# A change to a kernel

A Trainium2 kernel in Tile for eight cores. Each change is traced through the code before it is run; then its result is given, and at the end why.

## The inputs

From the reference program:

~~~python
D_MODEL = 1024
BATCH = 1
SEQ = 512
DEPTH = 2
N_ATTN_HEADS = 8
HEAD_DIM = D_MODEL // 16
ATTN_DIM = N_ATTN_HEADS * HEAD_DIM
Q_BLOCK = 128
FORGET_BIAS_MEAN = 3.0
POOL_WINDOWS = (2, 4, 8, 16)
N_POOL_GROUPS = len(POOL_WINDOWS)
POOL_GROUP_DIM = D_MODEL // 8
POOL_DIM = N_POOL_GROUPS * POOL_GROUP_DIM
EVEN_IN_DIM = 3 * ATTN_DIM + N_ATTN_HEADS + POOL_DIM
EVEN_MIX_DIM = ATTN_DIM + POOL_DIM
CONV_DIM = D_MODEL
CONV_WIDTH = 31
D_FF = 2816
FFN_CONV_WIDTH = 3
EPS = 1e-6
N_EVEN = (DEPTH + 1) // 2
N_ODD = DEPTH // 2
kernel_name = "fox_pool_conformer_convffn_hybrid"
_drawn_inputs = setup_float32
def setup_float32(seed: int = 0) -> dict:
    key = jax.random.key(0)
    ks = jax.random.split(key, 24)
    nrm = lambda k, shape, s: jax.random.normal(k, shape, jnp.float32) * s
    d = D_MODEL
    return {
        "x": nrm(ks[0], (BATCH, SEQ, d), 1.0),
        "even_norm_g": 1.0 + nrm(ks[1], (N_EVEN, d), 0.05),
        "even_w_in": nrm(ks[2], (N_EVEN, d, EVEN_IN_DIM), d ** -0.5),
        "even_b_f": FORGET_BIAS_MEAN + nrm(ks[3], (N_EVEN, N_ATTN_HEADS), 0.5),
        "even_q_norm_g": 1.0 + nrm(ks[4], (N_EVEN, HEAD_DIM), 0.05),
        "even_k_norm_g": 1.0 + nrm(ks[5], (N_EVEN, HEAD_DIM), 0.05),
        "even_w_pool": nrm(ks[6], (N_EVEN, N_POOL_GROUPS, POOL_GROUP_DIM, POOL_GROUP_DIM), POOL_GROUP_DIM ** -0.5),
        "even_pool_scale": 1.0 + nrm(ks[7], (N_EVEN, POOL_DIM), 0.1),
        "even_w_out": nrm(ks[8], (N_EVEN, EVEN_MIX_DIM, d), EVEN_MIX_DIM ** -0.5),
        "odd_norm_g": 1.0 + nrm(ks[9], (N_ODD, d), 0.05),
        "odd_w_pw1": nrm(ks[10], (N_ODD, d, 2 * CONV_DIM), d ** -0.5),
        "odd_dw_w": nrm(ks[11], (N_ODD, CONV_WIDTH, CONV_DIM), CONV_WIDTH ** -0.5),
        "odd_dw_b": nrm(ks[12], (N_ODD, CONV_DIM), 0.02),
        "odd_ln_g": 1.0 + nrm(ks[13], (N_ODD, CONV_DIM), 0.05),
        "odd_ln_b": nrm(ks[14], (N_ODD, CONV_DIM), 0.02),
        "odd_w_pw2": nrm(ks[15], (N_ODD, CONV_DIM, d), CONV_DIM ** -0.5),
        "ffn_norm_g": 1.0 + nrm(ks[16], (DEPTH, d), 0.05),
        "ffn_w_up": nrm(ks[17], (DEPTH, d, 2 * D_FF), d ** -0.5),
        "ffn_conv_w": nrm(ks[18], (DEPTH, FFN_CONV_WIDTH, 2 * D_FF), FFN_CONV_WIDTH ** -0.5),
        "ffn_conv_b": nrm(ks[19], (DEPTH, 2 * D_FF), 0.02),
        "ffn_w_down": nrm(ks[20], (DEPTH, D_FF, d), D_FF ** -0.5),
    }
def setup_float32(seed=0):
    import zlib
    import numpy as np
    out = dict(_drawn_inputs(seed))
    spreads = {}
    factors = {'even_q_norm_g': 6.48,
     'even_k_norm_g': 5.615,
     'odd_dw_b': 3.219,
     'odd_ln_b': 6.405,
     'ffn_conv_b': 3.261}
    for name, (base, spread) in spreads.items():
        noise = np.random.default_rng([zlib.crc32(name.encode()), seed]).standard_normal(out[name].shape)
        drawn = base * np.exp(spread * noise) if base else spread * noise
        out[name] = __import__('jax').numpy.asarray(drawn.astype(out[name].dtype))
    for name, factor in factors.items():
        out[name] = (out[name] * factor).astype(out[name].dtype)
    return out
def setup_inputs():
    return {k: jnp.asarray(v).astype(jnp.bfloat16) for k, v in setup_float32(0).items()}
~~~

## The kernel

This version passes the check below.

~~~python
import numpy as np
from concourse import mybir
import concourse.bass as bass
BF = mybir.dt.bfloat16
F32 = mybir.dt.float32
ALU = mybir.AluOpType
ACT = mybir.ActivationFunctionType
AX = mybir.AxisListType
ALL = [list(range(8))]
W8 = ("core_a", "core_b", "hbm")
D = 1024
SEQ = 512
FF = 2816
OWN = 352
MS = (128, 128, 96)
EPS = 1e-6
CHUNKS = ((0, 256), (256, 256))
def input_shard_spec():
    return {
        "even_b_f": (None, W8),
        "even_w_out": (None, None, W8),
        "odd_norm_g": (None, W8),
        "odd_dw_w": (None, None, W8),
        "odd_dw_b": (None, W8),
        "odd_ln_g": (None, W8),
        "odd_ln_b": (None, W8),
        "odd_w_pw2": (None, None, W8),
        "ffn_norm_g": (None, W8),
        "ffn_w_down": (None, W8, None),
    }
def _bands():
    t = np.arange(128)[None, :]
    s = np.arange(128)[:, None]
    rows = []
    for w in (2, 4, 8, 16):
        inside = (s <= t) & (s > t - w)
        first = inside / np.minimum(t + 1, w) - (s == t)
        later = inside / float(w) - (s == t)
        prev = ((s - 128) > t - w) / float(w)
        rows.append(np.concatenate([first, later, prev], axis=1))
    return np.concatenate(rows, axis=0).astype(np.float32)
def kernel(tc, ins, outs):
    nc = tc.nc
    V, S, G, T_ = nc.vector, nc.scalar, nc.gpsimd, nc.tensor
    idx = np.arange(128)
    tri = np.where(idx[:, None] <= idx[None, :], -1.0, 0.0)
    cmask = np.where(idx[None, :] > idx[:, None], -1e30, 0.0)
    consts = np.concatenate([np.eye(128), tri, cmask], axis=1).astype(np.float32)
    cdram = nc.inline_tensor(consts, name="consts")
    bdram = nc.inline_tensor(_bands(), name="bands")
    with tc.sbuf_pool(name="sb", bufs=1) as P, tc.sbuf_pool(name="wk", bufs=2) as WK, tc.psum_pool(name="ps", bufs=2) as PS:
        def psum(name, tag, dt=F32):
            return PS.tile([128, 512 if dt == F32 else 1024], dt, name=name, tag=tag)
        pid = nc.sync.partition_id()
        xt = P.tile([128, 4, D], BF, name="xt")
        xv = ins["x"][0].rearrange("(t p) d -> p t d", p=128)
        idf = P.tile([128, 128], F32, name="idf")
        cst = P.tile([128, 256], F32, name="cst")
        rows_g = P.tile([8, 128], BF, name="rows_g")
        S.preload_act_table_set("natural_log_exp_and_others")
        nc.scalar.dma_start(out=idf[:], in_=cdram[:, 0:128])
        for t in range(4):
            nc.scalar.dma_start(out=xt[:, t, :], in_=xv[:, t, :])
            if t == 0:
                nc.scalar.dma_start(out=rows_g[:], in_=ins["even_norm_g"][0].rearrange("(k p) -> k p", p=128))
        pid = nc.sync.partition_id()
        win = P.tile([128, 8, 257], BF, name="win")
        wv = ins["even_w_in"][0].rearrange("(k p) d -> p k d", p=128)
        nc.sync.dma_start(out=win[:, :, 0:64], in_=wv[:, :, bass.ds(pid * 64, 64)])
        nc.sync.dma_start(out=win[:, :, 64:128], in_=wv[:, :, bass.ds(pid * 64 + 512, 64)])
        nc.sync.dma_start(out=win[:, :, 128:192], in_=wv[:, :, bass.ds(pid * 64 + 1024, 64)])
        nc.sync.dma_start(out=win[:, :, 192:256], in_=wv[:, :, bass.ds(pid * 64 + 1544, 64)])
        nc.sync.dma_start(out=win[:, :, 256:257], in_=wv[:, :, bass.ds(pid + 1536, 1)])
        bf_bc = P.tile([128, 1], BF, name="bf_bc")
        nc.sync.dma_start(out=bf_bc[:], in_=ins["even_b_f"][0:1, 0:1].to_broadcast([128, 1]))
        qg = P.tile([64, 2], BF, name="qg")
        nc.sync.dma_start(out=qg[:, 0:1], in_=ins["even_q_norm_g"][0].unsqueeze(1))
        nc.sync.dma_start(out=qg[:, 1:2], in_=ins["even_k_norm_g"][0].unsqueeze(1))
        nc.sync.dma_start(out=cst[:], in_=cdram[:, 128:384])
        rows_a = P.tile([6, 128], BF, name="rows_a")
        rows_c = P.tile([35, 128], BF, name="rows_c")
        rows_b = P.tile([8, 2, 384], BF, name="rows_b")
        V.memset(rows_b[:], 0.0)
        band = P.tile([128, 384], F32, name="band")
        wc = P.tile([128, 8, 128], BF, name="wc")
        wpo = P.tile([128, 4, 128], BF, name="wpo")
        wpl = P.tile([128, 4, 128], BF, name="wpl")
        xo = P.tile([128, 4, 128], BF, name="xo")
        cwv = ins["ffn_conv_w"][:, :, :].rearrange("l t (h x) -> (l t) h x", h=2)
        cbv = ins["ffn_conv_b"][:, :].rearrange("l (h x) -> l h x", h=2)
        nc.sync.dma_start(out=wpl[:], in_=ins["even_w_pool"][0].rearrange("g c d -> c g d"))
        nc.sync.dma_start(out=wpo[:], in_=ins["even_w_out"][0, 512:1024, :].rearrange("(g d) c -> d g c", g=4))
        nc.sync.dma_start(out=wc[0:64, :, :], in_=ins["even_w_out"][0, 0:512, :].rearrange("(r p) c -> p r c", p=64))
        nc.sync.dma_start(out=rows_a[2:6, :], in_=ins["even_pool_scale"][0].rearrange("(k p) -> k p", p=128))
        nc.sync.dma_start(out=rows_a[0:2, :], in_=ins["ffn_norm_g"][:, :])
        nc.sync.dma_start(out=band[:], in_=bdram[bass.ds((pid // 2) * 128, 128), :])
        nc.sync.dma_start(out=xo[:], in_=xv[:, :, bass.ds(pid * 128, 128)])
        ups = [P.tile([128, 8, 2, OWN], BF, name=f"up{l}") for l in range(2)]
        downs = [P.tile([128, 3, D], BF, name=f"dn{l}") for l in range(2)]
        pw1 = P.tile([128, 8, 2, 128], BF, name="pw1")
        pw2 = P.tile([128, 8, 128], BF, name="pw2")
        def load_up(l, h):
            uv = ins["ffn_w_up"][l].rearrange("(k p) d -> p k d", p=128)
            nc.sync.dma_start(out=ups[l][:, :, h, :], in_=uv[:, :, bass.ds(pid * OWN + h * FF, OWN)])
        def load_down(l):
            nc.sync.dma_start(out=downs[l][:, 0:2, :], in_=ins["ffn_w_down"][l, 0:256, :].rearrange("(m p) d -> p m d", p=128))
            nc.sync.dma_start(out=downs[l][0:96, 2, :], in_=ins["ffn_w_down"][l, 256:352, :])
        def load_pw1(h):
            pv = ins["odd_w_pw1"][0].rearrange("(k p) d -> p k d", p=128)
            nc.sync.dma_start(out=pw1[:, :, h, :], in_=pv[:, :, bass.ds(pid * 128 + h * D, 128)])
        def load_pw2():
            nc.sync.dma_start(out=pw2[:], in_=ins["odd_w_pw2"][0].rearrange("(k p) d -> p k d", p=128))
        load_up(0, 0)
        load_up(0, 1)
        nc.sync.dma_start(out=rows_b[0:6, :, 0:OWN], in_=cwv[:, :, bass.ds(pid * OWN, OWN)])
        nc.sync.dma_start(out=rows_b[6:8, :, 0:OWN], in_=cbv[:, :, bass.ds(pid * OWN, OWN)])
        load_down(0)
        nc.sync.dma_start(out=rows_c[0:1, :], in_=ins["odd_norm_g"][:, :])
        nc.sync.dma_start(out=rows_c[1:2, :], in_=ins["odd_ln_g"][:, :])
        nc.sync.dma_start(out=rows_c[2:3, :], in_=ins["odd_ln_b"][:, :])
        nc.sync.dma_start(out=rows_c[3:4, :], in_=ins["odd_dw_b"][:, :])
        nc.sync.dma_start(out=rows_c[4:35, :], in_=ins["odd_dw_w"][0])
        ntri = cst[:, 0:128]
        idb = P.tile([128, 128], BF, name="idb")
        V.tensor_copy(idb[:], idf[:])
        mkb = P.tile([128, 128], BF, name="mkb")
        bandb = P.tile([128, 3, 128], BF, name="bandb")
        nones = P.tile([128, 128], F32, name="nones")
        G.memset(nones[:], -1.0)
        onesb = P.tile([128, 1], BF, name="onesb")
        G.memset(onesb[:], 1.0)
        mean64 = P.tile([64, 64], BF, name="mean64")
        G.memset(mean64[:], 1.0 / 64)
        nhalf = P.tile([128, 8], F32, name="nhalf")
        G.memset(nhalf[:], -0.5)
        zt = [[P.tile([128, 2, SEQ + 2], BF, name=f"z{l}_{m}") for m in range(3)] for l in range(2)]
        for l in range(2):
            for m in range(3):
                G.memset(zt[l][m][:, :, 0:2], 0.0)
        ub = P.tile([128, SEQ + 30], BF, name="ub")
        G.memset(ub[:, 0:30], 0.0)
        pg = P.tile([128, 8], F32, name="pg")
        pa = P.tile([128, 41], F32, name="pa")
        pb = P.tile([128, 48], F32, name="pb")
        pab = P.tile([128, 31], BF, name="pab")
        pbb = P.tile([128, 2, 3, 8], BF, name="pbb")
        def allgather(c, what, src, shape, dt=BF, name="ag", pattern="R p f -> S p R f", tag=None):
            dst = P.tile(shape, dt, name=name, tag=tag or name)
            with tc.collective(replica_groups=ALL, shared_outs=[dst[:]], sems=1, stream=f"{what}{c}") as cc:
                inc = cc.remote_dma_broadcast_einops(dst[:], src, remote_sem=cc.sems[0], repeat=pattern)
                cc.wait_inc(cc.sems[0], inc, acquire=[dst[:]])
            return dst
        def alltoall(c, what, src, shape, name):
            dst = P.tile(shape, BF, name=name, tag=f"rd{c}")
            with tc.collective(replica_groups=ALL, shared_outs=[dst[:]], sems=1, stream=f"{what}{c}") as cc:
                inc = cc.remote_dma_broadcast_einops(dst[:], src, remote_sem=cc.sems[0], rearrange="R p S f -> S p R f")
                cc.wait_inc(cc.sems[0], inc, acquire=[dst[:]])
            return dst
        def rsqrt_cols(src, n, scale, name):
            t = WK.tile([128, n], F32, name=name + "_ms")
            V.tensor_scalar(t[:], src, scale, EPS, ALU.mult, ALU.add)
            r = WK.tile([128, n], F32, name=name + "_r")
            G.tensor_tensor(r[:], t[:], nhalf[:, 0:n], ALU.pow)
            return r
        qT = P.tile([65, SEQ], F32, name="qT")
        kT = P.tile([65, SEQ], F32, name="kT")
        G.memset(qT[64:65, :], 1.0)
        zz = P.tile([128, 4, 128], BF, name="zz")
        logf = P.tile([128, 4], F32, name="logf")
        lpre = P.tile([128, 4], F32, name="lpre")
        xT = P.tile([128, 8, SEQ], BF, name="xT")
        ssx = P.tile([128, 4], F32, name="ssx")
        msx = P.tile([128, 4], F32, name="msx")
        emsb = P.tile([128, 2, 4], BF, name="emsb")
        rx = P.tile([128, 4], F32, name="rx")
        gqk = P.tile([64, 1], F32, name="gqk")
        bfl = P.tile([128, 1], F32, name="bfl")
        mixes = [P.tile([128, n], BF, name=f"mix{c}") for c, (s, n) in enumerate(CHUNKS)]
        pos = {}
        def chunk_of(t):
            for c, (s, n) in enumerate(CHUNKS):
                if s <= t * 128 < s + n:
                    return c, t * 128 - s
        def mix_x(c, t):
            tp = psum("tp", f"pu{c % 2}", BF)
            for k in range(8):
                T_.transpose(tp[:, k * 128:k * 128 + 128], xt[:, t, k * 128:(k + 1) * 128], idb[:])
            V.tensor_tensor(xT[:, :, t * 128:t * 128 + 128], tp[:].rearrange("p (k t) -> p k t", k=8), pg[:].unsqueeze(2).to_broadcast([128, 8, 128]), ALU.mult)
            junk = WK.tile([128, D], BF, name="junk")
            S.activation(junk[:], xt[:, t, :], ACT.Square, accum_out=ssx[:, t:t + 1])
            V.tensor_scalar(msx[:, t:t + 1], ssx[:, t:t + 1], 1.0 / D, EPS, ALU.mult, ALU.add)
            V.tensor_scalar(emsb[:, 0, t:t + 1], msx[:, t:t + 1], EPS, None, ALU.mult)
            V.scalar_tensor_tensor(emsb[:, 1, t:t + 1], msx[:, t:t + 1], EPS, emsb[:, 0, t:t + 1], ALU.mult, ALU.subtract)
            G.tensor_tensor(rx[:, t:t + 1], msx[:, t:t + 1], nhalf[:, 0:1], ALU.pow)
        def mix_gain():
            tpg = psum("tpg", "pcd", BF)
            T_.transpose(tpg[:, 0:8], rows_g[:], idb[0:8, 0:8])
            V.tensor_copy(pg[:], tpg[:, 0:8])
        def mix_qk(c, s, n):
            nt = n // 128
            pq = psum("pq", f"pu{c % 2}")
            for h in range(2):
                for k in range(8):
                    T_.matmul(pq[0:64, h * n:h * n + n], win[:, k, h * 64:h * 64 + 64], xT[:, k, s:s + n], start=(k == 0), stop=(k == 7))
            sq = WK.tile([64, 2 * n], BF, name="sqqk")
            S.activation(sq[:], pq[0:64, 0:2 * n], ACT.Square)
            return pq, sq
        def mix_qk2(s, n, pq, sq):
            nt = n // 128
            pm = psum("pm", "pcd")
            for h in range(2):
                for t in range(nt):
                    o = pm[0:64, h * n + t * 128:h * n + t * 128 + 128]
                    T_.matmul(o, mean64[:], sq[:, h * n + t * 128:h * n + t * 128 + 128], start=True, stop=False)
                    for i in range(2):
                        T_.matmul(o, emsb[:, i, s // 128 + t:s // 128 + t + 1].to_broadcast([128, 64]), idb[:], start=False, stop=(i == 1))
            rq = WK.tile([64, 2 * n], F32, name="rq")
            S.activation(rq[:], pm[0:64, 0:2 * n], ACT.Ln)
            S.activation(rq[:], rq[:], ACT.Exp, scale=-0.5)
            V.scalar_tensor_tensor(qT[0:64, s:s + n], pq[0:64, 0:n], gqk[:], rq[:, 0:n], ALU.mult, ALU.mult)
            V.tensor_tensor(kT[0:64, s:s + n], pq[0:64, n:2 * n], rq[:, n:2 * n], ALU.mult)
        def mix_v(t):
            pz = psum("pz", "ps")
            for k in range(8):
                T_.matmul(pz[:, 0:129], xT[:, k, t * 128:t * 128 + 128], win[:, k, 128:257], start=(k == 0), stop=(k == 7))
            S.activation(zz[:, t, :], pz[:, 0:128], ACT.Copy, scale=rx[:, t:t + 1])
            fl = WK.tile([128, 1], F32, name="fl")
            V.scalar_tensor_tensor(fl[:], pz[:, 128:129], rx[:, t:t + 1], bfl[:], ALU.mult, ALU.add)
            ab = WK.tile([128, 1], F32, name="ab")
            V.scalar_tensor_tensor(ab[:], fl[:], -1.0, fl[:], ALU.mult, ALU.min)
            S.activation(ab[:], ab[:], ACT.Exp)
            S.activation(ab[:], ab[:], ACT.Ln, bias=1.0)
            V.scalar_tensor_tensor(logf[:, t:t + 1], fl[:], 0.0, ab[:], ALU.min, ALU.subtract)
            if t == 1:
                V.tensor_copy(lpre[:, 1:2], logf[:, 0:1])
            elif t > 1:
                V.tensor_tensor(lpre[:, t:t + 1], lpre[:, t - 1:t], logf[:, t - 1:t], ALU.add)
        def mix_c(t):
            pc = psum("pcm", "ps")
            if t:
                T_.matmul(pc[:, 0:128], lpre[:, t:t + 1].to_broadcast([128, 128]), nones[:], start=True, stop=False)
            T_.matmul(pc[:, 0:128], logf[:, t:t + 1].to_broadcast([128, 128]), ntri, start=(t == 0), stop=True)
            V.tensor_copy(kT[64:65, t * 128:t * 128 + 128], pc[64:65, 0:128])
        def attn_s(c, t):
            w = (t + 1) * 128
            sp = psum("sp", f"pu{c % 2}")
            q = qT[:, t * 128:t * 128 + 128]
            if t:
                T_.matmul(sp[:, 0:t * 128], q, kT[:, 0:t * 128], start=True, stop=True)
            T_.matmul(sp[:, t * 128:w], q, kT[:, t * 128:w], start=True, stop=False)
            T_.matmul(sp[:, t * 128:w], idb[:], mkb[:], start=False, stop=True)
            st = WK.tile([128, 4], F32, name="st")
            V.reduce_max(st[:, 0:1], sp[:, 0:w], axis=AX.X)
            V.tensor_scalar(st[:, 1:2], st[:, 0:1], -1.0, None, ALU.mult)
            pr = WK.tile([128, SEQ], BF, name="pr")
            S.activation(pr[:, 0:w], sp[:, 0:w], ACT.Exp, bias=st[:, 1:2], accum_out=st[:, 2:3])
            V.reciprocal(st[:, 3:4], st[:, 2:3])
            dg = WK.tile([128, 128], BF, name="dg")
            V.tensor_scalar(dg[:], idb[:], st[:, 3:4], None, ALU.mult)
            return pr, dg
        def attn_o(t, pr, dg):
            w = (t + 1) * 128
            pt = psum("pt", "pcd")
            for j in range(t + 1):
                T_.matmul(pt[:, j * 128:j * 128 + 128], pr[:, j * 128:j * 128 + 128], dg[:], start=True, stop=True)
            pT = WK.tile([128, SEQ], BF, name="pT")
            S.activation(pT[:, 0:w], pt[:, 0:w], ACT.Copy)
            return pT
        def attn_v(t, pT):
            po = psum("po", "ps")
            for j in range(t + 1):
                T_.matmul(po[0:64, 0:128], zz[:, j, 0:64], pT[:, j * 128:j * 128 + 128], start=(j == 0), stop=(j == t))
            if t == 0:
                T_.matmul(po[64:128, 0:128], zz[:, t, 64:128], bandb[:, 0, :], start=True, stop=True)
            else:
                T_.matmul(po[64:128, 0:128], zz[:, t, 64:128], bandb[:, 1, :], start=True, stop=False)
                T_.matmul(po[64:128, 0:128], zz[:, t - 1, 64:128], bandb[:, 2, :], start=False, stop=True)
            c, o = chunk_of(t)
            V.tensor_copy(mixes[c][:, o:o + 128], po[:, 0:128])
            if o + 128 == CHUNKS[c][1]:
                pos[c] = allgather(c, "x", mixes[c][:], [128, 8, CHUNKS[c][1]], name=f"gm{c}", tag=f"gm{c}")
        dgf = [[P.tile([128, 6, 128], BF, name=f"dgf{l}_{m}") for m in range(3)] for l in range(2)]
        dgw = P.tile([128, 31, 128], BF, name="dgw")
        x0 = P.tile([128, SEQ], F32, name="x0")
        xg0 = P.tile([128, SEQ], BF, name="xg0")
        ov = outs[0][0].rearrange("(t p) d -> p t d", p=128)
        def chunk(c):
            s, n = CHUNKS[c]
            nt = n // 128
            u = n / 256.0
            def bcast(cols, name):
                p = psum(name, "ps")
                for i, col in enumerate(cols):
                    T_.transpose(p[:, i * 128:i * 128 + 128], col.to_broadcast([128, 128]), idf[:])
                return p
            def residual(ps, x, xg, g, name):
                pay = WK.tile([128, n], BF, name=f"pay{c}")
                V.scalar_tensor_tensor(pay[:], ps, g, xg, ALU.mult, ALU.add)
                gx = allgather(c, "x", pay[:], [128, 8, n], name=name + f"gx{c}", tag=f"gx{c}")
                xn = P.tile([128, n], F32, name=name + f"x{c}")
                V.tensor_tensor(xn[:], ps, x, ALU.add)
                sq = WK.tile([128, n], BF, name=f"sqx{c}")
                S.activation(sq[:], xn[:], ACT.Square)
                return xn, gx, sq
            def stats(srcs, name):
                w = nt * len(srcs)
                p = psum("pss", "ps")
                for i, src in enumerate(srcs):
                    for t in range(nt):
                        T_.matmul(p[:, i * nt + t:i * nt + t + 1], src[:, t * 128:t * 128 + 128], onesb[:], start=True, stop=True)
                sss = WK.tile([128, w], F32, name=f"sss{c}_{w}")
                V.tensor_copy(sss[:], p[:, 0:w])
                return allgather(c, "s", sss[:], [128, 8, w], dt=F32, name=name + f"{c}")
            def total(gs, w):
                sr = WK.tile([128, w], F32, name=f"sr{w}")
                V.reduce_sum(sr[:], gs[:].rearrange("p r t -> p t r"), axis=AX.X)
                return sr
            def inv_rms(gs):
                return rsqrt_cols(total(gs, nt)[:], nt, 1.0 / D, "rn")
            def rb_tile(r):
                pr = bcast([r[:, t:t + 1] for t in range(nt)], "prb")
                rb = WK.tile([128, n], F32, name=f"rb{c}")
                S.activation(rb[:], pr[:, 0:n], ACT.Copy)
                return rb
            def ffn(l, gx, gs):
                pus, hds = [], []
                def up(m):
                    ms = MS[m]
                    pu = psum("pu", f"pu{c % 2}")
                    for h in range(2):
                        for k in range(8):
                            T_.matmul(pu[0:ms, h * n:h * n + n], ups[l][:, k, h, m * 128:m * 128 + ms], gx[:, k, :], start=(k == 0), stop=(k == 7))
                    pus.append(pu)
                def evac(m):
                    ms = MS[m]
                    V.tensor_tensor(zt[l][m][0:ms, :, s + 2:s + 2 + n], pus[m][0:ms, 0:2 * n].rearrange("p (h t) -> p h t", h=2),
                                    rb[0:ms, :].unsqueeze(1).to_broadcast([ms, 2, n]), ALU.mult)
                def conv(m):
                    ms = MS[m]
                    pc = psum("pcv", "pcd")
                    for h in range(2):
                        for j in range(3):
                            T_.matmul(pc[0:ms, h * n:h * n + n], dgf[l][m][0:ms, h * 3 + j, 0:ms], zt[l][m][0:ms, h, s + j:s + j + n], start=(j == 0), stop=(j == 2))
                    sg = WK.tile([128, n], BF, name="sg")
                    S.activation(sg[0:ms, :], pc[0:ms, 0:n], ACT.Silu, bias=pb[0:ms, m * 8 + 6 + l:m * 8 + 7 + l])
                    hd = WK.tile([128, n], BF, name=f"hd{m}")
                    V.scalar_tensor_tensor(hd[0:ms, :], pc[0:ms, n:2 * n], pb[0:ms, (3 + m) * 8 + 6 + l:(3 + m) * 8 + 7 + l], sg[0:ms, :], ALU.add, ALU.mult)
                    hds.append(hd)
                up(0)
                r = inv_rms(gs)
                yield (1.75 * u, 0.0)
                up(1)
                rb = rb_tile(r)
                evac(0)
                yield (2.1 * u, 0.3)
                evac(1)
                up(2)
                conv(0)
                yield (2.4 * u, 0.3)
                evac(2)
                conv(1)
                yield (0.65 * u, 0.6)
                conv(2)
                yield (0.65 * u, 1.0)
                sd = WK.tile([128, 8, n], BF, name=f"sd{c}")
                step = 512 // n
                for i, d0 in enumerate(range(0, 8, step)):
                    pd = psum("pd", "pcd")
                    for d in range(step):
                        for m, ms in enumerate(MS):
                            T_.matmul(pd[:, d * n:d * n + n], downs[l][0:ms, m, (d0 + d) * 128:(d0 + d + 1) * 128], hds[m][0:ms, :], start=(m == 0), stop=(m == 2))
                    o, i_ = sd[:, d0:d0 + step, :], pd[:, 0:step * n].rearrange("p (d t) -> p d t", d=step)
                    if i % 2 == 0:
                        S.activation(o, i_, ACT.Copy)
                    else:
                        V.tensor_copy(o, i_)
                rd = alltoall(c, "x", sd[:], [128, 8, n], name=f"rd{l}_{c}")
                yield (2.6 * u, 1.8 + 1.4 * u)
                return rd
            def scaled(x, g, name):
                t = WK.tile([128, n], BF, name=name + f"{c}")
                V.tensor_scalar(t[:], x, g, None, ALU.mult)
                return t
            ts = range(s // 128, s // 128 + nt)
            for t in ts:
                mix_x(c, t)
            yield (0.6 * u, 1.0 + 1.5 * u if c else 4.0)
            pq, sq = mix_qk(c, s, n)
            for t in ts:
                mix_v(t)
            yield (3.0 * u, 0.0)
            mix_qk2(s, n, pq, sq)
            for t in ts:
                mix_c(t)
            yield (1.3 * u, 0.6 + 1.6 * u)
            prs = [attn_s(c, t) for t in ts]
            yield (0.8 * u, 1.0 + 1.2 * u)
            pTs = [attn_o(t, *p) for t, p in zip(ts, prs)]
            yield (0.3 * u, 1.0)
            for t, pT in zip(ts, pTs):
                attn_v(t, pT)
            if c == nch - 1:
                S.preload_act_table_set("silu_and_others")
            yield (0.4 * u, 1.3 + 1.5 * u)
            gm = pos[c]
            px = psum("px", "ps")
            for k in range(8):
                T_.matmul(px[:, 0:n], wc[:, k, :], gm[:, k, :], start=(k == 0), stop=(k == 7))
            x, gx, sq = residual(px[:, 0:n], x0[:, s:s + n], xg0[:, s:s + n], pa[:, 0:1], "a")
            yield (0.9 * u, 0.6 + 0.7 * u)
            gs = stats([sq], "ags")
            yield (0.15, 1.6)
            rd = yield from ffn(0, gx, gs)
            xg = scaled(x[:], pa[:, 2:3], "xg")
            pr = psum("prd", "ps")
            for k in range(8):
                T_.matmul(pr[:, 0:n], idb[:], rd[:, k, :], start=(k == 0), stop=(k == 7))
            x, gx, sq = residual(pr[:, 0:n], x[:], xg[:], pa[:, 2:3], "b")
            yield (0.9 * u, 0.6 + 0.7 * u)
            gs = stats([sq], "bgs")
            yield (0.15, 1.6)
            pgs = psum("pgp", f"pu{c % 2}")
            for h in (1, 0):
                for k in range(8):
                    T_.matmul(pgs[:, h * n:h * n + n], pw1[:, k, h, :], gx[:, k, :], start=(k == 0), stop=(k == 7))
            r = inv_rms(gs)
            yield (1.75 * u, 0.0)
            rb = rb_tile(r)
            gz = WK.tile([128, n], BF, name="gz")
            V.tensor_tensor(gz[:], pgs[:, n:2 * n], rb[:], ALU.mult)
            th = WK.tile([128, n], BF, name="th")
            S.activation(th[:], gz[:], ACT.Tanh, scale=0.5)
            az = WK.tile([128, n], BF, name="az")
            V.scalar_tensor_tensor(az[:], pgs[:, 0:n], 0.5, rb[:], ALU.mult, ALU.mult)
            V.scalar_tensor_tensor(ub[:, 30 + s:30 + s + n], th[:], 1.0, az[:], ALU.add, ALU.mult)
            yield (0.4 * u, 0.8 + 1.2 * u)
            pv_ = psum("pdw", "pcd")
            for j in range(31):
                T_.matmul(pv_[:, 0:n], dgw[:, j, :], ub[:, s + j:s + j + n], start=(j == 0), stop=(j == 30))
            cb = WK.tile([128, 2, n], BF, name="cb")
            S.activation(cb[:, 1, :], pv_[:, 0:n], ACT.Square, bias=pa[:, 5:6])
            V.tensor_scalar(cb[:, 0, :], pv_[:, 0:n], pa[:, 5:6], None, ALU.add)
            cu = WK.tile([128, n], F32, name=f"cu{c}")
            V.tensor_scalar(cu[:], pv_[:, 0:n], pa[:, 5:6], None, ALU.add)
            yield (3.5 * u, 0.3 + 0.4 * u)
            gs = stats([cb[:, 0, :], cb[:, 1, :]], "gst")
            yield (0.2, 3.2)
            mv = total(gs, 2 * nt)
            m2 = WK.tile([128, nt], F32, name="m2")
            V.scalar_tensor_tensor(m2[:], mv[:, 0:nt], 1.0 / D / D, mv[:, 0:nt], ALU.mult, ALU.mult)
            va = WK.tile([128, nt], F32, name="va")
            V.scalar_tensor_tensor(va[:], mv[:, nt:2 * nt], 1.0 / D, m2[:], ALU.mult, ALU.subtract)
            V.tensor_scalar(va[:], va[:], 0.0, EPS, ALU.max, ALU.add)
            r = WK.tile([128, nt], F32, name="rl")
            G.tensor_tensor(r[:], va[:], nhalf[:, 0:nt], ALU.pow)
            nm = WK.tile([128, nt], F32, name="nm")
            V.scalar_tensor_tensor(nm[:], mv[:, 0:nt], -1.0 / D, r[:], ALU.mult, ALU.mult)
            pbc = bcast([r[:, t:t + 1] for t in range(nt)] + [nm[:, t:t + 1] for t in range(nt)], "pbc")
            ln = WK.tile([128, n], F32, name="lnt")
            V.tensor_tensor(ln[:], pbc[:, 0:n], cu[:], ALU.mult)
            V.tensor_tensor(ln[:], pbc[:, n:2 * n], ln[:], ALU.add)
            y = WK.tile([128, n], BF, name=f"y{c}")
            S.activation(y[:], ln[:], ACT.Silu, scale=pa[:, 3:4], bias=pa[:, 4:5])
            gy = allgather(c, "x", y[:], [128, 8, n], name=f"gy{c}", tag=f"gm{c}")
            yield (0.7 * u, 1.7 + 2.2 * u)
            xg = scaled(x[:], pa[:, 1:2], "xg")
            px = psum("px2", "ps")
            for k in range(8):
                T_.matmul(px[:, 0:n], pw2[:, k, :], gy[:, k, :], start=(k == 0), stop=(k == 7))
            x, gx, sq = residual(px[:, 0:n], x[:], xg[:], pa[:, 1:2], "c")
            yield (0.9 * u, 0.6 + 0.7 * u)
            gs = stats([sq], "cgs")
            yield (0.15, 1.6)
            rd = yield from ffn(1, gx, gs)
            xb = scaled(x[:], 1.0, "xg")
            pf = psum("pf", "ps")
            for t in range(nt):
                o = pf[:, t * 128:t * 128 + 128]
                T_.matmul(o, xb[:, t * 128:t * 128 + 128], idb[:], start=True, stop=False)
                for k in range(8):
                    T_.matmul(o, rd[:, k, t * 128:t * 128 + 128], idb[:], start=False, stop=(k == 7))
            fo = WK.tile([128, nt, 128], BF, name=f"fo{c}")
            V.tensor_copy(fo[:], pf[:, 0:n].rearrange("p (t f) -> p t f", t=nt))
            fin = allgather(c, "x", fo[:], [128, nt, 8, 128], name=f"fin{c}", tag=f"gm{c}", pattern="R p t f -> S p t R f")
            nc.sync.dma_start(out=ov[:, s // 128:s // 128 + nt, :], in_=fin[:].rearrange("p t r f -> p t (r f)"))
            yield (1.0 * u, 0.0)
        def prep_a():
            tpa = psum("tpa", "ps", BF)
            T_.transpose(tpa[:, 0:6], rows_a[:], idb[0:6, 0:6])
            V.tensor_copy(pa[:, 0:2], tpa[:, 0:2])
            V.tensor_copy(pa[:, 37:41], tpa[:, 2:6])
        def prep_b():
            tpb = psum("tpb", "ps", BF)
            for h in range(2):
                for m in range(3):
                    o = (h * 3 + m) * 8
                    T_.transpose(tpb[:, o:o + 8], rows_b[:, h, m * 128:m * 128 + 128], idb[0:8, 0:8])
            V.tensor_copy(pb[:], tpb[:, 0:48])
            V.tensor_copy(pbb[:], pb[:].rearrange("p (h m j) -> p h m j", h=2, m=3))
        def prep_c():
            tpc = psum("tpc", "ps", BF)
            T_.transpose(tpc[:, 0:35], rows_c[:], idb[0:35, 0:35])
            V.tensor_copy(pa[:, 2:37], tpc[:, 0:35])
            V.tensor_copy(pab[:], pa[:, 6:37])
        def prep_wout():
            tpo = psum("tpo", "ps", BF)
            for t in range(4):
                T_.transpose(tpo[:, t * 128:t * 128 + 128], xo[:, t, :], idb[:])
            V.tensor_copy(x0[:], tpo[:, 0:SEQ])
            V.tensor_scalar(xg0[:], tpo[:, 0:SEQ], pa[:, 0:1], None, ALU.mult)
            tpw = psum("tpw", "pcd", BF)
            wpT = P.tile([128, 4, 128], BF, name="wpT")
            for g in range(4):
                T_.transpose(tpw[:, g * 128:g * 128 + 128], wpl[:, g, :], idb[:])
            V.tensor_tensor(wpT[:], tpw[:, 0:512].rearrange("p (g c) -> p g c", g=4), pa[:, 37:41].unsqueeze(2).to_broadcast([128, 4, 128]), ALU.mult)
            for q in range(2):
                pwc = psum("pwc", "pcd")
                for r in range(4):
                    rr = q * 4 + r
                    g, hf = rr // 2, rr % 2
                    T_.matmul(pwc[64:128, r * 128:r * 128 + 128], wpT[:, g, hf * 64:hf * 64 + 64], wpo[:, g, :], start=True, stop=True)
                V.tensor_copy(wc[64:128, q * 4:q * 4 + 4, :], pwc[64:128, 0:512].rearrange("p (r c) -> p r c", r=4))
        def build_dgf(l, m):
            V.tensor_tensor(dgf[l][m][:].rearrange("p (h j) c -> p h j c", h=2), idb[:].unsqueeze(1).unsqueeze(1).to_broadcast([128, 2, 3, 128]),
                            pbb[:, :, m, l * 3:l * 3 + 3].unsqueeze(3).to_broadcast([128, 2, 3, 128]), ALU.mult)
        def build_dgw(j0, j1):
            V.tensor_tensor(dgw[:, j0:j1, :], idb[:].unsqueeze(1).to_broadcast([128, j1 - j0, 128]),
                            pab[:, j0:j1].unsqueeze(2).to_broadcast([128, j1 - j0, 128]), ALU.mult)
        def gate(tile_ap):
            V.memset(tile_ap, 0.0)
        ms = tc.manual_schedule()
        ms.__enter__()
        wz = P.tile([128, 512], BF, name="wz")
        V.memset(wz[:], 0.0)
        def warm(k):
            p = psum("warm", "ps")
            for _ in range(k):
                T_.matmul(p[:], wz[:, 0:128], wz[:], start=True, stop=True)
        def early_consts():
            V.tensor_copy(bfl[:], bf_bc[:])
            V.scalar_tensor_tensor(gqk[:], qg[:, 0:1], 0.125, qg[:, 1:2], ALU.mult, ALU.mult)
            V.tensor_copy(mkb[:], cst[:, 128:256])
        def late(load, tile_ap):
            def f():
                gate(tile_ap)
                load()
            return f
        nch = len(CHUNKS)
        warm(5)
        mix_gain()
        fills = [lambda: build_dgf(0, 1), lambda: build_dgf(0, 2), None, prep_c]
        at = {
            (0, 0): [early_consts, lambda: warm(3)],
            (0, 4): [lambda: V.tensor_copy(bandb[:], band[:].rearrange("p (a b) -> p a b", a=3)), prep_a],
            (0, 5): [prep_wout, prep_b, lambda: build_dgf(0, 0)],
        }
        fills += [late(lambda: load_pw1(1), pw1[0:1, 0, 1, 0:1]), lambda: build_dgw(0, 8), late(lambda: load_pw1(0), pw1[0:1, 0, 0, 0:1]), lambda: build_dgw(8, 16),
                  late(load_pw2, pw2[0:1, 0, 0:1]), lambda: build_dgw(16, 24), late(lambda: load_up(1, 0), ups[1][0:1, 0, 0, 0:1]), lambda: build_dgw(24, 31),
                  late(lambda: load_up(1, 1), ups[1][0:1, 0, 1, 0:1]), None, late(lambda: load_down(1), downs[1][0:1, 0, 0:1])]
        fills += [(lambda m=m: build_dgf(1, m)) for m in range(3)]
        gens, ready, steps = [], [], []
        for c in range(nch):
            gens.append(chunk(c))
            ready.append(1.2 * c)
            steps.append(0)
        now = 0.0
        live = set(range(nch))
        while live:
            c = min((c for c in sorted(live) if c == 0 or steps[c - 1] > steps[c] or (c - 1) not in live), key=lambda c: (max(ready[c], now), c))
            try:
                pe, lat = next(gens[c])
            except StopIteration:
                live.discard(c)
                continue
            steps[c] += 1
            now = max(now, ready[c]) + pe
            ready[c] = now + lat
            for f in at.get((c, steps[c] - 1), ()):
                f()
            if fills and steps[0] > 6:
                f = fills.pop(0)
                if f:
                    f()
        ms.__exit__(None, None, None)
~~~

## The check

Each version is built for the chip and then run in the instruction-level simulator with its race detector on. The run must end, and the outputs must be finite and agree with the reference within bounds. A version can fail by a data race, a semaphore race, a deadlock, NaN or inf, wrong values, a read of memory that it has not written, or a refusal by the build. The simulator fills memory that was never written with NaN and refuses most reads of bytes that still belong to an earlier tile. Tile gives a tile its slot at its first write; tiles of one tag take their slots in the order in which the code first writes them, while other ready work may be reordered; a deadlock over slots is found when the kernel is built. The race detector takes semaphore waits and drains, with what follows from them, as order. Queue order serves between TensorE's matmuls and transposes, except in the row-tile case below; on another engine it does not order a compute instruction's write after an earlier compute instruction's read, whatever the distance. It also counts as data races, when nothing orders them, two engines on one PSUM bank and 32-partition quadrant, reads included; two matmuls from different row tiles of one tiling mode into one bank and quadrant; and two Pool instructions in which different Q7 cores both read or both write the same 16 partitions, the cores being counted from each operand's start partition. A wait on an engine's compute instruction covers its earlier compute instructions. Most reads of SBUF or PSUM bytes last written under another tensor's name are refused, padding included.

## Change 1, to the kernel above

~~~diff
--- before.py
+++ after.py
@@ -142,7 +142,6 @@
         pg = P.tile([128, 8], F32, name="pg")
         pa = P.tile([128, 41], F32, name="pa")
         pb = P.tile([128, 48], F32, name="pb")
-        pab = P.tile([128, 31], BF, name="pab")
         pbb = P.tile([128, 2, 3, 8], BF, name="pbb")
         def allgather(c, what, src, shape, dt=BF, name="ag", pattern="R p f -> S p R f", tag=None):
             dst = P.tile(shape, dt, name=name, tag=tag or name)
@@ -219,22 +218,27 @@
             S.activation(rq[:], rq[:], ACT.Exp, scale=-0.5)
             V.scalar_tensor_tensor(qT[0:64, s:s + n], pq[0:64, 0:n], gqk[:], rq[:, 0:n], ALU.mult, ALU.mult)
             V.tensor_tensor(kT[0:64, s:s + n], pq[0:64, n:2 * n], rq[:, n:2 * n], ALU.mult)
-        def mix_v(t):
-            pz = psum("pz", "ps")
-            for k in range(8):
-                T_.matmul(pz[:, 0:129], xT[:, k, t * 128:t * 128 + 128], win[:, k, 128:257], start=(k == 0), stop=(k == 7))
-            S.activation(zz[:, t, :], pz[:, 0:128], ACT.Copy, scale=rx[:, t:t + 1])
-            fl = WK.tile([128, 1], F32, name="fl")
-            V.scalar_tensor_tensor(fl[:], pz[:, 128:129], rx[:, t:t + 1], bfl[:], ALU.mult, ALU.add)
-            ab = WK.tile([128, 1], F32, name="ab")
+        def mix_v(s, n):
+            nt, t0 = n // 128, s // 128
+            fl = WK.tile([128, nt], F32, name="fl")
+            pzs = []
+            for i in range(nt):
+                t = t0 + i
+                pz = psum("pz", "ps")
+                for k in range(8):
+                    T_.matmul(pz[:, 0:129], xT[:, k, t * 128:t * 128 + 128], win[:, k, 128:257], start=(k == 0), stop=(k == 7))
+                V.scalar_tensor_tensor(fl[:, i:i + 1], pz[:, 128:129], rx[:, t:t + 1], bfl[:], ALU.mult, ALU.add)
+                S.activation(zz[:, t, :], pz[:, 0:128], ACT.Copy, scale=rx[:, t:t + 1])
+            ab = WK.tile([128, nt], F32, name="ab")
             V.scalar_tensor_tensor(ab[:], fl[:], -1.0, fl[:], ALU.mult, ALU.min)
             S.activation(ab[:], ab[:], ACT.Exp)
             S.activation(ab[:], ab[:], ACT.Ln, bias=1.0)
-            V.scalar_tensor_tensor(logf[:, t:t + 1], fl[:], 0.0, ab[:], ALU.min, ALU.subtract)
-            if t == 1:
-                V.tensor_copy(lpre[:, 1:2], logf[:, 0:1])
-            elif t > 1:
-                V.tensor_tensor(lpre[:, t:t + 1], lpre[:, t - 1:t], logf[:, t - 1:t], ALU.add)
+            V.scalar_tensor_tensor(logf[:, t0:t0 + nt], fl[:], 0.0, ab[:], ALU.min, ALU.subtract)
+            for t in range(t0, t0 + nt):
+                if t == 1:
+                    V.tensor_copy(lpre[:, 1:2], logf[:, 0:1])
+                elif t > 1:
+                    V.tensor_tensor(lpre[:, t:t + 1], lpre[:, t - 1:t], logf[:, t - 1:t], ALU.add)
         def mix_c(t):
             pc = psum("pcm", "ps")
             if t:
@@ -324,6 +328,9 @@
                 return rb
             def ffn(l, gx, gs):
                 pus, hds = [], []
+                if l:
+                    need("l")
+                    need("f")
                 def up(m):
                     ms = MS[m]
                     pu = psum("pu", f"pu{c % 2}")
@@ -386,8 +393,7 @@
                 mix_x(c, t)
             yield (0.6 * u, 1.0 + 1.5 * u if c else 4.0)
             pq, sq = mix_qk(c, s, n)
-            for t in ts:
-                mix_v(t)
+            mix_v(s, n)
             yield (3.0 * u, 0.0)
             mix_qk2(s, n, pq, sq)
             for t in ts:
@@ -434,6 +440,7 @@
             V.scalar_tensor_tensor(az[:], pgs[:, 0:n], 0.5, rb[:], ALU.mult, ALU.mult)
             V.scalar_tensor_tensor(ub[:, 30 + s:30 + s + n], th[:], 1.0, az[:], ALU.add, ALU.mult)
             yield (0.4 * u, 0.8 + 1.2 * u)
+            need("w")
             pv_ = psum("pdw", "pcd")
             for j in range(31):
                 T_.matmul(pv_[:, 0:n], dgw[:, j, :], ub[:, s + j:s + j + n], start=(j == 0), stop=(j == 30))
@@ -501,12 +508,11 @@
             tpc = psum("tpc", "ps", BF)
             T_.transpose(tpc[:, 0:35], rows_c[:], idb[0:35, 0:35])
             V.tensor_copy(pa[:, 2:37], tpc[:, 0:35])
-            V.tensor_copy(pab[:], pa[:, 6:37])
         def prep_wout():
             tpo = psum("tpo", "ps", BF)
             for t in range(4):
                 T_.transpose(tpo[:, t * 128:t * 128 + 128], xo[:, t, :], idb[:])
-            V.tensor_copy(x0[:], tpo[:, 0:SEQ])
+            S.activation(x0[:], tpo[:, 0:SEQ], ACT.Copy)
             V.tensor_scalar(xg0[:], tpo[:, 0:SEQ], pa[:, 0:1], None, ALU.mult)
             tpw = psum("tpw", "pcd", BF)
             wpT = P.tile([128, 4, 128], BF, name="wpT")
@@ -519,13 +525,17 @@
                     rr = q * 4 + r
                     g, hf = rr // 2, rr % 2
                     T_.matmul(pwc[64:128, r * 128:r * 128 + 128], wpT[:, g, hf * 64:hf * 64 + 64], wpo[:, g, :], start=True, stop=True)
-                V.tensor_copy(wc[64:128, q * 4:q * 4 + 4, :], pwc[64:128, 0:512].rearrange("p (r c) -> p r c", r=4))
+                o, i_ = wc[64:128, q * 4:q * 4 + 4, :], pwc[64:128, 0:512].rearrange("p (r c) -> p r c", r=4)
+                if q:
+                    S.activation(o, i_, ACT.Copy)
+                else:
+                    V.tensor_copy(o, i_)
         def build_dgf(l, m):
             V.tensor_tensor(dgf[l][m][:].rearrange("p (h j) c -> p h j c", h=2), idb[:].unsqueeze(1).unsqueeze(1).to_broadcast([128, 2, 3, 128]),
                             pbb[:, :, m, l * 3:l * 3 + 3].unsqueeze(3).to_broadcast([128, 2, 3, 128]), ALU.mult)
         def build_dgw(j0, j1):
-            V.tensor_tensor(dgw[:, j0:j1, :], idb[:].unsqueeze(1).to_broadcast([128, j1 - j0, 128]),
-                            pab[:, j0:j1].unsqueeze(2).to_broadcast([128, j1 - j0, 128]), ALU.mult)
+            for j in range(j0, j1):
+                S.activation(dgw[:, j, :], idb[:], ACT.Copy, scale=pa[:, 6 + j:7 + j])
         def gate(tile_ap):
             V.memset(tile_ap, 0.0)
         ms = tc.manual_schedule()
@@ -548,16 +558,34 @@
         nch = len(CHUNKS)
         warm(5)
         mix_gain()
-        fills = [lambda: build_dgf(0, 1), lambda: build_dgf(0, 2), None, prep_c]
+        loads = [late(lambda: load_pw1(1), pw1[0:1, 0, 1, 0:1]), late(lambda: load_pw1(0), pw1[0:1, 0, 0, 0:1]), late(load_pw2, pw2[0:1, 0, 0:1]),
+                 late(lambda: load_up(1, 0), ups[1][0:1, 0, 0, 0:1]), late(lambda: load_up(1, 1), ups[1][0:1, 0, 1, 0:1]), late(lambda: load_down(1), downs[1][0:1, 0, 0:1])]
+        dws = [("w", lambda j=j: build_dgw(j, min(j + 4, 31))) for j in range(0, 31, 4)]
+        fills = [("w", prep_c)]
+        for i in range(8):
+            fills += dws[i:i + 1] + [("l", f) for f in loads[i:i + 1]]
+        fills += [("f", lambda m=m: build_dgf(1, m)) for m in range(3)]
+        def need(key):
+            for f in [f for f in fills if f[0] == key]:
+                fills.remove(f)
+                f[1]()
         at = {
             (0, 0): [early_consts, lambda: warm(3)],
-            (0, 4): [lambda: V.tensor_copy(bandb[:], band[:].rearrange("p (a b) -> p a b", a=3)), prep_a],
-            (0, 5): [prep_wout, prep_b, lambda: build_dgf(0, 0)],
+            (0, 2): [lambda: V.tensor_copy(bandb[:], band[:].rearrange("p (a b) -> p a b", a=3)), prep_a, prep_wout],
+            (0, 5): [prep_b, lambda: build_dgf(0, 0)],
+            (0, 6): [lambda: build_dgf(0, 1)],
+            (0, 7): [lambda: build_dgf(0, 2)],
         }
-        fills += [late(lambda: load_pw1(1), pw1[0:1, 0, 1, 0:1]), lambda: build_dgw(0, 8), late(lambda: load_pw1(0), pw1[0:1, 0, 0, 0:1]), lambda: build_dgw(8, 16),
-                  late(load_pw2, pw2[0:1, 0, 0:1]), lambda: build_dgw(16, 24), late(lambda: load_up(1, 0), ups[1][0:1, 0, 0, 0:1]), lambda: build_dgw(24, 31),
-                  late(lambda: load_up(1, 1), ups[1][0:1, 0, 1, 0:1]), None, late(lambda: load_down(1), downs[1][0:1, 0, 0:1])]
-        fills += [(lambda m=m: build_dgf(1, m)) for m in range(3)]
+        SILU = 10
+        def allowed(c):
+            k = steps[c]
+            if c and steps[c - 1] <= k and (c - 1) in live:
+                return False
+            if c and k in (1, 2) and steps[c - 1] < (4, 6)[k - 1]:
+                return False
+            if k == SILU and min(steps) < 5:
+                return False
+            return True
         gens, ready, steps = [], [], []
         for c in range(nch):
             gens.append(chunk(c))
@@ -566,19 +594,17 @@
         now = 0.0
         live = set(range(nch))
         while live:
-            c = min((c for c in sorted(live) if c == 0 or steps[c - 1] > steps[c] or (c - 1) not in live), key=lambda c: (max(ready[c], now), c))
+            c = min((c for c in sorted(live) if allowed(c)), key=lambda c: (max(ready[c], now), c))
             try:
                 pe, lat = next(gens[c])
             except StopIteration:
                 live.discard(c)
                 continue
             steps[c] += 1
-            now = max(now, ready[c]) + pe
+            now = max(now, ready[c]) + 1.15 * pe
             ready[c] = now + lat
             for f in at.get((c, steps[c] - 1), ()):
                 f()
             if fills and steps[0] > 6:
-                f = fills.pop(0)
-                if f:
-                    f()
+                fills.pop(0)[1]()
         ms.__exit__(None, None, None)
~~~

### Trace

1. Inventory, in diff order.
- `pab` (62 bytes per partition) goes away.
- `mix_v(t)` becomes `mix_v(s, n)`. It has one `fl` and one `ab` of `[128, nt]`, two `pz` banks of tag `ps`, and writes `logf` in one slice.
- `ffn` gains `need("l")` and `need("f")` when `l` is 1; `need("w")` stands before `pdw`.
- `prep_c` loses the `pab` copy. `x0` and half of `wc[64:128]` are evacuated by ScalarE.
- `build_dgw` becomes one ScalarE Copy per tap with `scale=pa[:, 6+j:7+j]`.
- `fills` becomes tagged pairs, `at` is moved about, and `allowed` steers the two chunks, with `pe` scaled by 1.15.

2. `mix_v` for chunk 0: nt=2, t0=0. The first trip writes `pz[:, 0:129]` in one `ps` slot, then `fl[:, 0:1]` and `zz[:, 0, :]` read it. The second trip takes the other slot. Are both slots free? The only other user of `ps` before it (`warm`) ends within its own emission, so no `ps` tile is held open by a later step. VectorE and ScalarE both read one bank; Tile serializes two engines on one bank of a tensor, so that pair does not collide.

3. Is all of `fl` written before `V.scalar_tensor_tensor(ab[:], fl[:], -1.0, fl[:], ...)`? Columns 0 and 1 are written by i=0 and i=1, and nt is 2 in both chunks. `ab` = -|fl|, then Exp and Ln(1+·), as before, over two columns. `logf[:, 0:2]` is written before `lpre[:, 1:2]` copies `logf[:, 0:1]`. In chunk 1, t=2 reads `lpre[:, 1:2]` and `logf[:, 1:2]` from chunk 0, and t=3 reads `lpre[:, 2:3]`, written one instruction earlier under Tile's tracking. `lpre` column 0 is never read, since `mix_c` guards it with `if t:`. Values are unchanged.

4. Step numbers of a chunk, from 0: 0 `mix_x`, 1 `mix_qk` and `mix_v`, 2 `mix_qk2` and `mix_c`, 3 `attn_s`, 4 `attn_o`, 5 `attn_v`, 6 `px` residual, 7 stats, 8 to 13 `ffn(0)`, 14 residual b, 15 stats, 16 `pgs`, 17 gate, 18 `pdw`. Moved producers are checked against these.
- `bandb` is written at (0,2), read at 5.
- `prep_a` precedes `prep_wout` in the (0,2) list, so `pa[:, 0:1]` and `pa[:, 37:41]` exist for `xg0` and `wpT`.
- `x0`, `xg0` and `wc[64:128]` are first read at 6.
- `prep_b` at (0,5) writes `pbb` before `build_dgf(0, 0)`. `dgf[0][1]` comes after 6 and `dgf[0][2]` after 7; the first conv is at 10.

5. `prep_wout` at (0,2): `tpo` takes `ps`; `tpw`, `pwc`, `pwc` take `pcd`, three tiles over two slots. The third waits for the read of `tpw` by the `wpT` multiply, which is emitted earlier. Is a `pcd` tile still open from step 2? `pm` was read by the Ln in the same step. Chunk 1 cannot hold one either, as its step 1 needs `steps[0]` of 4. No slot cycle appears.

6. New ScalarE operands. `S.activation(x0[:], tpo[:, 0:SEQ], ACT.Copy)` reads bf16 from PSUM and writes fp32 to SBUF; the Trainium skill's PSUM page allows ScalarE reads of any dtype at element alignment. For `pwc[64:128]` both operands begin at partition 64. `pa[:, 6+j:7+j]` is an fp32 `[128,1]` scale, the form `rx` already has for `zz`. The `pa` taps are exact copies of bf16 values, so times the identity they give the same `dgw`.

7. Does `dgw` get every tap? j runs 0, 4, ..., 28 with ends 4, 8, ..., 31: eight pieces, the last of three taps. `fills` is `prep_c`, then dw0, l0, dw1, l1, ..., dw5, l5, dw6, dw7, then three `f`: 18 entries. `dws[i:i + 1]` and `loads[i:i + 1]` give an empty list past the end, so nothing is lost.

8. When does each fill land? The first pop follows chunk 0's step 6, where `steps[0]` is 7. `prep_c` is therefore out before step 14 reads `pa[:, 2:3]`. `pw1` halves are pops 3 and 5; chunk 0 alone makes ten pops (after 6 to 15) before step 16 reads them. `pw2` is pop 7, well before `px2`. At step 18 `need("w")` flushes any remaining taps, with `prep_c` first in list order. `need("l")` flushes `ups[1]` and `downs[1]` before `up(0)`, and `need("f")` the `dgf[1]` tiles before their conv. `need` iterates over a copied list, and `remove` on tuples of distinct lambdas finds the right one. The name is bound before the first `next`.

9. Could `min` meet an empty sequence? Chunk 0 is barred only at k=10 with `min(steps)` below 5. Then chunk 1 has at most 4 steps, 10 > k, and the bars at k=1 and 2 ask for 4 and 6. So chunk 1 is allowed. When chunk 1 reaches 10, chunk 0 is past 10 and the minimum is 10. Once chunk 0 leaves `live`, its count stays high. The loop ends.

10. Do the changed interleavings overfill any tag? `pr` and `dg` have two slots and one chunk uses both between steps 3 and 4. Chunk 1's step 2 needs `steps[0]` of 6, so its step 3 follows chunk 0's steps 4 and 5. `pT` closes likewise. `pq` lives over steps 1 to 2 in `pu{c}`, one tag per chunk. In `ffn`, `pu` still has three tiles over two slots, the third emitted after `evac(0)`, and `rn_r`, `hd{m}` and `cb` need at most one per chunk of their two slots.

11. Cross-chunk data: `zt` columns s and s+1, `ub` history, and `kT`/`zz` of chunk 0 are read by chunk 1 at a step chunk 0 has already emitted, because `steps[c - 1] <= k` still bars equality. Collectives of stream `x0`/`x1` keep per-chunk order, identical on all cores.

12. Silu in chunk 0 may be emitted before chunk 1's `preload_act_table_set("silu_and_others")`, since only 5 completed steps are demanded and the preload is in the sixth. The skill's ScalarE page says a load is put before every activation that needs one, so this costs time rather than values. How the preload call acts in the builder is not printed.

13. Space: `pab` leaves and the data in `fl`/`ab` grows by 4 bytes each per partition, so space is no concern.

14. Weighing: no fault was found. The riskiest new accesses are the `dgw` taps spread over fills and the moved `prep_wout`. The first is closed by `need("w")`, the second by its place in `at[(0, 2)]` after `prep_a` and ahead of step 6. The forecast is a pass, with residual doubt over slot behaviour under the new order.

Verdict before the run: it passes the check (chance of passing: 88 in 100).

### Result

The version passed the check.

## Why change 1 passed

A near version read memory that it had not written, or went out of bounds:

~~~text
concourse.bass_interp.WorkerFailure: Worker process crashed during simulation: 1 (exit code 1), 2 (exit code 1), 3 (exit code 1), 4 (exit code 1), 5 (exit code 1), 6 (exit code 1), 7 (exit code 1), 8 (exit code 1)
Worker 1 raised RuntimeError: Attempt to read data for sbuf tensor dgw_214 (id: 65) accessed memory that's uninitialized
(The other workers' errors are in this exception's `raised`, and on stderr.)
~~~

From that version to this one:

~~~diff
--- before.py
+++ after.py
@@ -329,4 +329,7 @@
             def ffn(l, gx, gs):
                 pus, hds = [], []
+                if l:
+                    need("l")
+                    need("f")
                 def up(m):
                     ms = MS[m]
@@ -438,4 +441,5 @@
             V.scalar_tensor_tensor(ub[:, 30 + s:30 + s + n], th[:], 1.0, az[:], ALU.add, ALU.mult)
             yield (0.4 * u, 0.8 + 1.2 * u)
+            need("w")
             pv_ = psum("pdw", "pcd")
             for j in range(31):
@@ -557,7 +561,13 @@
         loads = [late(lambda: load_pw1(1), pw1[0:1, 0, 1, 0:1]), late(lambda: load_pw1(0), pw1[0:1, 0, 0, 0:1]), late(load_pw2, pw2[0:1, 0, 0:1]),
                  late(lambda: load_up(1, 0), ups[1][0:1, 0, 0, 0:1]), late(lambda: load_up(1, 1), ups[1][0:1, 0, 1, 0:1]), late(lambda: load_down(1), downs[1][0:1, 0, 0:1])]
-        fills = [prep_c] + [(lambda j=j: build_dgw(j, min(j + 2, 31))) for j in range(0, 31, 2)]
-        fills = [f for i in range(16) for f in fills[i:i + 1] + (loads[i // 2:i // 2 + 1] if i % 2 else [])] + fills[16:]
-        fills += [(lambda m=m: build_dgf(1, m)) for m in range(3)]
+        dws = [("w", lambda j=j: build_dgw(j, min(j + 4, 31))) for j in range(0, 31, 4)]
+        fills = [("w", prep_c)]
+        for i in range(8):
+            fills += dws[i:i + 1] + [("l", f) for f in loads[i:i + 1]]
+        fills += [("f", lambda m=m: build_dgf(1, m)) for m in range(3)]
+        def need(key):
+            for f in [f for f in fills if f[0] == key]:
+                fills.remove(f)
+                f[1]()
         at = {
             (0, 0): [early_consts, lambda: warm(3)],
@@ -597,6 +607,4 @@
                 f()
             if fills and steps[0] > 6:
-                f = fills.pop(0)
-                if f:
-                    f()
+                fills.pop(0)[1]()
         ms.__exit__(None, None, None)
~~~

The easiest place to break was `dgw`, whose 31 taps are written by deferred fills and all read by chunk 0's `pdw` loop, generator step 18.

Fills leave one per scheduler step once `steps[0] > 6`. Chunk 0's steps 6 to 17 therefore supply 12 pops before step 18, and chunk 1 adds a number that depends on the `min` over `ready`.

In the near version the list held `prep_c`, 16 pieces of at most two taps and six loads ahead of the `dgf(1, m)` builds. The last taps were pop 23, so chunk 1 had to supply 11. The message, `dgw_214` read uninitialized, shows that too few had come. Likely the reader was chunk 0's `dgw[:, j, :]` matmul; the message names only the tensor.

The passing version uses eight pieces, the last at pop 15, and no longer trusts the count. `need("w")`, emitted just before `pv_ = psum("pdw", "pcd")`, runs every remaining `"w"` entry in list order; `prep_c` has already left at pop 1, so `pa` precedes the taps.

The rule, from the code and the message: a tile's writer must be emitted before its reader, because a dependency is drawn only on writes already traced. Four-tap pieces without `need("w")` would still need three pops from chunk 1; not run.

On a chip. No chip run of this version is shown, and a pass in the simulator leaves that open.

The trace in hindsight. Steps 7 and 8 decided it: 18 entries, one pop per step, and `need("w")` flushing the remaining taps ahead of step 18. Step 14 named the same access and the same closing line.

Recounted: eight pieces ending at tap 31, ten pops before step 16, `pw1` at pops 3 and 5, `pw2` at pop 7, and generator steps 0 to 18 all agree with the code. 

Step 12 rested on the unprinted behaviour of `preload_act_table_set`. The pass settles, in the simulator, that the Silu and preload order did no harm there. It also settles step 14's doubt over slots under the new interleaving.

To carry over. When producers of a tile are deferred to a queue drained once per scheduler step, count the pops guaranteed before the first reader, or find the line that forces the remaining producers out before that read.
